# Output projection moved from plain fp32 matmuls to split F32R matmuls, with the split scheduled inside attention and the second-norm loop

A Trainium2 kernel in raw Bass, reviewed for correctness before it was run.

## The reference

~~~python
import math
import jax, jax.numpy as jnp
from jax import lax
import numpy as np
D_MODEL = 1024
BATCH = 1
SEQ = 1024
DEPTH = 1
CHUNK = 64
Q_BLOCK = 128
D_MIX = D_MODEL
LRU_WIDTH = D_MIX // 2
LRU_BLOCKS = 8
LRU_BLOCK_W = LRU_WIDTH // LRU_BLOCKS
CONV_W = 4
LRU_C = 8.0
ATT_WIDTH = D_MIX - LRU_WIDTH
N_HEADS = 4
HEAD_DIM = ATT_WIDTH // (2 * N_HEADS)
V_DIM = 2 * HEAD_DIM
IN_COLS = 2 * LRU_WIDTH + 3 * ATT_WIDTH
N_GROUPS = 4
EXPERTS_PER_GROUP = 4
N_EXPERTS = N_GROUPS * EXPERTS_PER_GROUP
TOP_K_IN_GROUP = 2
D_EXPERT = D_MODEL // 2
EPS = 1e-6
NEG_BIG = -1e30
kernel_name = "hybrid_rglru_diffattn_hiermoe"
def rms_norm(x, g):
    xf = x.astype(jnp.float32)
    y = xf * lax.rsqrt(jnp.mean(xf * xf, axis=-1, keepdims=True) + EPS)
    return (y * g.astype(jnp.float32)).astype(x.dtype)
def alibi_slopes(n_heads):
    return jnp.exp2(-8.0 * jnp.arange(1, n_heads + 1, dtype=jnp.float32) / n_heads)
def causal_depthwise_conv(x, w, b):
    S = x.shape[1]
    xp = jnp.pad(x, ((0, 0), (CONV_W - 1, 0), (0, 0)))
    y = b
    for j in range(CONV_W):
        y = y + xp[:, j:j + S] * w[j]
    return y
def rg_lru(xc, w_a, b_a, w_x, b_x, lam):
    B, S, _ = xc.shape
    f32 = jnp.float32
    xf = xc.astype(f32)
    xb = xf.reshape(B, S, LRU_BLOCKS, LRU_BLOCK_W)
    r = jax.nn.sigmoid(jnp.einsum('bsnc,ncd->bsnd', xb, w_a.astype(f32)).reshape(B, S, LRU_WIDTH) + b_a.astype(f32))
    i = jax.nn.sigmoid(jnp.einsum('bsnc,ncd->bsnd', xb, w_x.astype(f32)).reshape(B, S, LRU_WIDTH) + b_x.astype(f32))
    log_a = -LRU_C * r * jax.nn.softplus(-lam.astype(f32))
    a = jnp.exp(log_a)
    u = jnp.sqrt(-jnp.expm1(2.0 * log_a)) * (i * xf)
    def combine(left, right):
        a1, b1 = left
        a2, b2 = right
        return a1 * a2, a2 * b1 + b2
    _, h = lax.associative_scan(combine, (a, u), axis=1)
    return h.astype(xc.dtype)
def diff_attention(q, k, v, lam, slopes):
    S = q.shape[1]
    f32 = jnp.float32
    scale = HEAD_DIM ** -0.5
    outs = []
    for blk in range(S // Q_BLOCK):
        q0 = blk * Q_BLOCK
        q1 = q0 + Q_BLOCK
        qb = q[:, q0:q1].astype(f32)
        kb = k[:, :q1].astype(f32)
        vb = v[:, :q1].astype(f32)
        s = jnp.einsum('bqhcd,bkhcd->bhcqk', qb, kb) * scale
        tq = jnp.arange(q0, q1)
        tk = jnp.arange(q1)
        dist = jnp.abs(tq[:, None] - tk[None, :]).astype(f32)
        allowed = (tk[None, :] // CHUNK) <= (tq[:, None] // CHUNK)
        bias = jnp.where(allowed[None], -slopes[:, None, None] * dist[None], NEG_BIG)
        p = jax.nn.softmax(s + bias[None, :, None], axis=-1)
        w = p[:, :, 0] - lam * p[:, :, 1]
        outs.append(jnp.einsum('bhqk,bkhe->bqhe', w, vb))
    return jnp.concatenate(outs, axis=1)
def hier_moe(xt, w_rg, b_rg, w_re, b_re, w_g, w_u, w_d):
    f32 = jnp.float32
    xf = xt.astype(f32)
    p_group = jax.nn.softmax(xf @ w_rg.astype(f32) + b_rg.astype(f32), axis=-1)
    g_gate, g_idx = lax.top_k(p_group, 1)
    e_logits = jnp.einsum('td,gde->tge', xf, w_re.astype(f32)) + b_re.astype(f32)
    sel = jnp.take_along_axis(e_logits, g_idx[:, :, None], axis=1)[:, 0]
    p_exp = jax.nn.softmax(sel, axis=-1)
    e_w, e_idx = lax.top_k(p_exp, TOP_K_IN_GROUP)
    e_w = e_w / jnp.sum(e_w, axis=-1, keepdims=True)
    gates = g_gate * e_w
    expert_id = g_idx * EXPERTS_PER_GROUP + e_idx
    dense_gates = jnp.einsum('tk,tke->te', gates, jax.nn.one_hot(expert_id, N_EXPERTS, dtype=f32))
    y = jnp.zeros_like(xf)
    for e in range(N_EXPERTS):
        hid = jax.nn.silu(xt @ w_g[e]) * (xt @ w_u[e])
        y = y + dense_gates[:, e:e + 1] * (hid @ w_d[e]).astype(f32)
    return y.astype(xt.dtype)
def setup_inputs(seed: int = 0) -> dict:
    key = jax.random.key(seed)
    ks = jax.random.split(key, 32)
    f32 = jnp.float32
    L = DEPTH
    def nrm(k, shape, std):
        return std * jax.random.normal(k, shape, f32)
    u = jax.random.uniform(ks[9], (L, LRU_WIDTH), f32, 0.9, 0.999)
    sig = u ** (1.0 / LRU_C)
    lru_lambda = jnp.log(sig) - jnp.log1p(-sig)
    return {
        'x': nrm(ks[0], (BATCH, SEQ, D_MODEL), 1.0),
        'norm1_g': 1.0 + nrm(ks[1], (L, D_MODEL), 0.02),
        'w_in': nrm(ks[2], (L, D_MODEL, IN_COLS), D_MODEL ** -0.5),
        'conv_w': nrm(ks[3], (L, CONV_W, LRU_WIDTH), CONV_W ** -0.5),
        'conv_b': nrm(ks[4], (L, LRU_WIDTH), 0.01),
        'w_gate_a': nrm(ks[5], (L, LRU_BLOCKS, LRU_BLOCK_W, LRU_BLOCK_W), LRU_BLOCK_W ** -0.5),
        'b_gate_a': nrm(ks[6], (L, LRU_WIDTH), 0.01),
        'w_gate_x': nrm(ks[7], (L, LRU_BLOCKS, LRU_BLOCK_W, LRU_BLOCK_W), LRU_BLOCK_W ** -0.5),
        'b_gate_x': nrm(ks[8], (L, LRU_WIDTH), 0.01),
        'lru_lambda': lru_lambda,
        'lru_out_g': 1.0 + nrm(ks[10], (L, LRU_WIDTH), 0.02),
        'q_norm_g': 1.0 + nrm(ks[11], (L, HEAD_DIM), 0.02),
        'k_norm_g': 1.0 + nrm(ks[12], (L, HEAD_DIM), 0.02),
        'lambda_q1': nrm(ks[13], (L, HEAD_DIM), 0.1),
        'lambda_k1': nrm(ks[14], (L, HEAD_DIM), 0.1),
        'lambda_q2': nrm(ks[15], (L, HEAD_DIM), 0.1),
        'lambda_k2': nrm(ks[16], (L, HEAD_DIM), 0.1),
        'sub_norm_g': 1.0 + nrm(ks[17], (L, V_DIM), 0.02),
        'w_out': nrm(ks[18], (L, D_MIX, D_MODEL), D_MIX ** -0.5),
        'norm2_g': 1.0 + nrm(ks[19], (L, D_MODEL), 0.02),
        'w_router_group': nrm(ks[20], (L, D_MODEL, N_GROUPS), D_MODEL ** -0.5),
        'b_router_group': nrm(ks[21], (L, N_GROUPS), 0.01),
        'w_router_expert': nrm(ks[22], (L, N_GROUPS, D_MODEL, EXPERTS_PER_GROUP), D_MODEL ** -0.5),
        'b_router_expert': nrm(ks[23], (L, N_GROUPS, EXPERTS_PER_GROUP), 0.01),
        'w_expert_gate': nrm(ks[24], (L, N_EXPERTS, D_MODEL, D_EXPERT), D_MODEL ** -0.5),
        'w_expert_up': nrm(ks[25], (L, N_EXPERTS, D_MODEL, D_EXPERT), D_MODEL ** -0.5),
        'w_expert_down': nrm(ks[26], (L, N_EXPERTS, D_EXPERT, D_MODEL), D_EXPERT ** -0.5),
    }
def reference(x, norm1_g, w_in, conv_w, conv_b, w_gate_a, b_gate_a, w_gate_x, b_gate_x,
              lru_lambda, lru_out_g, q_norm_g, k_norm_g, lambda_q1, lambda_k1, lambda_q2,
              lambda_k2, sub_norm_g, w_out, norm2_g, w_router_group, b_router_group,
              w_router_expert, b_router_expert, w_expert_gate, w_expert_up, w_expert_down):
    B, S, D = x.shape
    f32 = jnp.float32
    slopes = alibi_slopes(N_HEADS)
    splits = [LRU_WIDTH, 2 * LRU_WIDTH, 2 * LRU_WIDTH + ATT_WIDTH, 2 * LRU_WIDTH + 2 * ATT_WIDTH]
    h = x
    for l in range(DEPTH):
        lambda_init = 0.8 - 0.6 * math.exp(-0.3 * l)
        hn = rms_norm(h, norm1_g[l])
        proj = hn @ w_in[l]
        x_lru, g_lru, q, k, v = jnp.split(proj, splits, axis=-1)
        xc = causal_depthwise_conv(x_lru, conv_w[l], conv_b[l])
        y_lru = rg_lru(xc, w_gate_a[l], b_gate_a[l], w_gate_x[l], b_gate_x[l], lru_lambda[l]) * jax.nn.gelu(g_lru)
        y_lru = rms_norm(y_lru, lru_out_g[l])
        q = rms_norm(q.reshape(B, S, N_HEADS, 2, HEAD_DIM), q_norm_g[l])
        k = rms_norm(k.reshape(B, S, N_HEADS, 2, HEAD_DIM), k_norm_g[l])
        v = v.reshape(B, S, N_HEADS, V_DIM)
        lam = (jnp.exp(jnp.sum(lambda_q1[l].astype(f32) * lambda_k1[l].astype(f32)))
               - jnp.exp(jnp.sum(lambda_q2[l].astype(f32) * lambda_k2[l].astype(f32)))
               + lambda_init)
        o = diff_attention(q, k, v, lam, slopes)
        o = rms_norm(o, sub_norm_g[l]) * (1.0 - lambda_init)
        y_att = o.reshape(B, S, ATT_WIDTH).astype(h.dtype)
        h = h + jnp.concatenate([y_lru.astype(h.dtype), y_att], axis=-1) @ w_out[l]
        hn2 = rms_norm(h, norm2_g[l]).reshape(B * S, D)
        h = h + hier_moe(hn2, w_router_group[l], b_router_group[l], w_router_expert[l],
                         b_router_expert[l], w_expert_gate[l], w_expert_up[l],
                         w_expert_down[l]).reshape(B, S, D)
    return h
_drawn_inputs = setup_inputs
def setup_inputs(seed=0):
    import zlib
    import numpy as np
    out = dict(_drawn_inputs(seed))
    spreads = {}
    factors = {'b_gate_a': 8.0,
     'b_gate_x': 8.0,
     'q_norm_g': 3.499,
     'k_norm_g': 3.623,
     'sub_norm_g': 3.729,
     'norm2_g': 2.805,
     'b_router_group': 23.797,
     'b_router_expert': 8.0}
    for name, (base, spread) in spreads.items():
        noise = np.random.default_rng([zlib.crc32(name.encode()), seed]).standard_normal(out[name].shape)
        drawn = base * np.exp(spread * noise) if base else spread * noise
        out[name] = __import__('jax').numpy.asarray(drawn.astype(out[name].dtype))
    for name, factor in factors.items():
        out[name] = (out[name] * factor).astype(out[name].dtype)
    return out
~~~

## The kernel before

This version passed the check below.

Parts that the change does not touch are left out, as marked.

~~~python
import math
from contextlib import ExitStack
import concourse.bass as bass
from concourse import mybir
F32 = mybir.dt.float32
F32R = mybir.dt.float32r
U32 = mybir.dt.uint32
I32 = mybir.dt.int32
ALU = mybir.AluOpType
ACT = mybir.ActivationFunctionType
AX = mybir.AxisListType
P = 128
EPS = 1e-6
NEG_BIG = -1e30
LAMBDA_INIT = 0.8 - 0.6 * math.exp(-0.3 * 0)
LRU_C = 8.0
CHUNK = 64
def build_block(nc, x, norm1_g, w_in, conv_w, conv_b, w_gate_a, b_gate_a, w_gate_x, b_gate_x,
                lru_lambda, lru_out_g, q_norm_g, k_norm_g, lambda_q1, lambda_k1, lambda_q2, lambda_k2,
                sub_norm_g, w_out, norm2_g, w_router_group, b_router_group, w_router_expert,
                b_router_expert, w_expert_gate, w_expert_up, w_expert_down, out, hn2_dram):
    T, D = x.shape[1], x.shape[2]
    NB = T // P
    KD = D // P
    NG, EPG = b_router_expert.shape[1], b_router_expert.shape[2]
    NE = NG * EPG
    DE = w_expert_gate.shape[3]
    KE = DE // P
    HALF = 512
    NM = 4
    HD = q_norm_g.shape[1]
    NR = NG + NG * EPG
    MAX_TILES = NE + (2 * T - NE) // P
    LIST = MAX_TILES + 1
    RING = 4
    assert D == 1024 and T == 1024 and NM * P == 512 and DE == HALF and LIST <= 32
    BASE = 16512
# ... lines 38 to 52 left out
    XW = 4 + T
# ... lines 54 to 57 left out
    k = at("k", A1 + 4112 + 4096, [P, NM, T])
    xs_a = at("xs_a", A1, [P, NB // 2, D])
    xs_b = at("xs_b", A2, [P, NB // 2, D])
    g1b = at("g1b", A1 + 4112 + 2048, [P, D])
    gg = at("gg", A2, [P, NM, T])
    wraw = at("wraw", A2 + 4096, [P, 2, KD, P])
    wih = at("wih", A2 + 6144, [P, RING, KD, P], F32R)
    wil = at("wil", A2 + 10240, [P, RING, KD, P], F32R)
    xc = at("xc", A2 + 14336, [P, 2, T])
    r = at("r", A2 + 16384, [P, T])
    ig = at("ig", A2 + 17408, [P, T])
    th = at("th", A2 + 18432, [P, 2, T])
    sq = at("sq", A3, [P, 2, HALF])
    rt = at("rt", A3 + 1024, [P, 2, HALF])
    yr = at("yr", A3, [P, T])
    junk = at("junk", A3, [P, D])
    qz = at("qz", A2 + 16384, [P, 2, 2, T])
    pr = at("pr", A0 + 4096, [P, 3, 2, T])
    wT = at("wT", A0 + 10240, [P, 2, T])
    nd = at("nd", A2 + 14336, [P, T])
    ndt = at("ndt", A2 + 15360, [P, T])
    osb = at("osb", A0 + 12288, [P, 2, NB, P])
    osq = at("osq", A0 + 14336, [P, NB, P])
    yatt = at("yatt", A0, [P, NM, T])
    wout = at("wout", A2 + 4096, [P, KD, D])
    xr = at("xr", A3, [P, 2, D])
    g2b = at("g2b", A2 + 12288, [P, D])
    wr = at("wr", A2 + 13312, [P, KD, NR])
    h = at("h", A0 + 4096, [P, 2, D])
    hn2 = at("hn2", A0 + 6144, [P, 2, D])
    hn2T = at("hn2T", A0 + 8192, [P, 2, KD, P])
    junk2 = at("junk2", A2 + 14336, [P, D])
    rc = [A0 + 12288]
    def route(name, shape, dt=F32):
        n = 1
# ... lines 93 to 128 left out
    NC = 4
    KC = KD // NC
# ... lines 131 to 157 left out
    NV = 39
    vc = const("vc", [P, 40])
    CW, CB, BA, BX, LAM, LG, QG, KG, SG = 0, 16, 20, 24, 28, 32, 36, 37, 38
# ... lines 161 to 185 left out
    ps = nc.alloc_psum_tensor("ps", [P, 8, HALF], F32)
    xT_ps = ps[:, 2:4, :].rearrange("p a n -> p (a n)")
    y_ps = ps[:, 4:6, :].rearrange("p a n -> p (a n)")
    with ExitStack() as ctx:
        def sem(name):
            return ctx.enter_context(nc.semaphore(name))
# ... lines 192 to 227 left out
        y_rms = sem("y_rms")
        lru_ready = sem("lru_ready")
        qk_sq = sem("qk_sq")
        qk_mm = sem("qk_mm")
        qk_rms = sem("qk_rms")
        qk_done = sem("qk_done")
        v_evac = sem("v_evac")
        qz_ready = sem("qz_ready")
        qz_zeroed = sem("qz_zeroed")
        s_done = sem("s_done")
        s_biased = sem("s_biased")
        s_nmax = sem("s_nmax")
        p_ready = sem("p_ready")
        w_ready = sem("w_ready")
        t_done = sem("t_done")
        t_evac = sem("t_evac")
        pv_done = sem("pv_done")
        o_evac = sem("o_evac")
        o_ms = sem("o_ms")
        o_pow = sem("o_pow")
        o_normed = sem("o_normed")
        wout_landed = sem("wout_landed")
        xr_landed = [sem(f"xr_landed{i}") for i in range(2)]
        op_done = sem("op_done")
        h_ready = sem("h_ready")
        h_rms = sem("h_rms")
        hn2_ready = sem("hn2_ready")
        h_stored = [sem(f"h_stored{i}") for i in range(2)]
        hn2_stored = [sem(f"hn2_stored{i}") for i in range(2)]
        pad_ready = sem("pad_ready")
        pad_stored = sem("pad_stored")
        xt2_done = sem("xt2_done")
        xt2_evac = sem("xt2_evac")
# ... lines 261 to 289 left out
        NI = NM * NB
        slope = [2.0 ** (-8.0 * (hh + 1) / NM) for hh in range(NM)]
        ORDER = [7, 0, 6, 1, 5, 2, 4, 3]
        def item(t):
            return t // NB, ORDER[t % NB]
        Y_AT = 6
        tslots = []
        for t in range(NI):
            tslots.append(("w", t))
            if t % NB == Y_AT and t >= NB:
                tslots.append(("y", t // NB - 1))
        tslots.append(("y", NM - 1))
        tpos = {s: n for n, s in enumerate(tslots)}
        def unit_columns(u):
            return (u % 2 * NM + u // 2) * P if u < 2 * NM else u * P
        W_EXPERTS = (w_expert_gate, w_expert_up, w_expert_down)
        def part_of(j, c, e):
            rows = (KD, KD, KE)[j] * P // NC
            return W_EXPERTS[j][0, e, c * rows:(c + 1) * rows, :]
        block = ctx.enter_context(nc.Block())
        @block.sync
        def _(sp_):
            def load_unit(u):
# ... lines 313 to 341 left out
            sp_.wait_ge(group_done, 5 * NB)
            sp_.dma_start(wout[:, :, :], w_out[0].rearrange("(k p) n -> p k n", p=P)).then_inc(wout_landed, 16)
            sp_.dma_start(wr[:, :, 0:NG], w_router_group[0].rearrange("(k p) n -> p k n", p=P)).then_inc(wout_landed, 16)
            for gq in range(NG):
                sp_.dma_start(wr[:, :, NG + gq * EPG:NG + (gq + 1) * EPG],
                              w_router_expert[0, gq].rearrange("(k p) n -> p k n", p=P)).then_inc(wout_landed, 16)
            sp_.dma_start(g2b[:, :], norm2_g.to_broadcast([P, D])).then_inc(wout_landed, 16)
            sp_.wait_ge(lru_ready, NM)
            for b in range(2):
                sp_.dma_start(xr[:, b, :], x[0, b * P:(b + 1) * P, :]).then_inc(xr_landed[b], 16)
            sp_.wait_ge(pv_done, NI)
            for j in range(3):
                for c in range(NC):
                    sp_.dma_start(raw[:, j, c, :].rearrange("p (k n) -> p k n", n=(DE, DE, D)[j]),
                                  part_of(j, c, 0).rearrange("(k p) n -> p k n", p=P)).then_inc(we_landed[j][c], 16)
            sp_.wait_ge(pad_ready, 1)
            sp_.dma_start(hn2_dram[T:T + P, :], ysb[:, :]).then_inc(pad_stored, 16)
            for b in range(NB):
                sp_.wait_ge(h_ready, b + 1)
                sp_.dma_start(out[b * P:(b + 1) * P, :], h[:, b % 2, :]).then_inc(h_stored[b % 2], 16)
                if b + 2 < NB:
                    sp_.dma_start(xr[:, b % 2, :], x[0, (b + 2) * P:(b + 3) * P, :]).then_inc(xr_landed[b % 2], 16)
                sp_.wait_ge(hn2_ready, b + 1)
                sp_.dma_start(hn2_dram[b * P:(b + 1) * P, :], hn2[:, b % 2, :]).then_inc(hn2_stored[b % 2], 16)
            def load_matrix(j, e):
                for c in range(NC):
                    sp_.wait_ge(lo_ready[j], e * NC + (c + 1 - NC))
                    src = part_of(j, c, bass.ds(e, 1)).rearrange("o (k p) n -> p (o k) n", p=P) if not isinstance(e, int) \
                        else part_of(j, c, e).rearrange("(k p) n -> p k n", p=P)
                    sp_.dma_start(raw[:, j, c, :].rearrange("p (k n) -> p k n", n=(DE, DE, D)[j]),
                                  src).then_inc(we_landed[j][c], 16)
            load_matrix(0, 1)
            load_matrix(1, 1)
            with sp_.Fori(1, NE - 1) as e:
# ... lines 376 to 383 left out
        def _(pool):
# ... lines 385 to 411 left out
            pool.dma_start(out[T:T + P, :], ysb[:, :]).then_inc(scattered, 16)
            pool.wait_ge(t_done, len(tslots))
            step(nc.gpsimd.memset(below[:], 0.0))
            step(nc.gpsimd.affine_select(out=below[:], in_=below[:], compare_op=ALU.is_gt, fill=-1.0,
# ... lines 416 to 471 left out
        def _(act):
# ... lines 473 to 477 left out
            A = nc.scalar.activation
            def unit_high(u):
                act.wait_ge(w_landed[u % 2], 16 * (u // 2 + 1))
                if u >= RING:
                    act.wait_ge(group_done, 2 * (u - RING) + 2)
                A(wih[:, u % RING, :, :], wraw[:, u % 2, :, :], ACT.Copy).then_inc(w_high, 1)
            for b in range(NB + 2):
                if b < NB:
# ... lines 486 to 490 left out
                if b >= 2:
                    bb = b - 2
                    act.wait_ge(hn_transposed, bb + 1)
                    A(hnTh[:, :, bb * P:(bb + 1) * P], ps[:, 2 * (bb % 3):2 * (bb % 3) + 2, :]
                      .rearrange("p a (k n) -> p (a k) n", n=P), ACT.Copy).then_inc(hnT_act, 1)
                if b >= NB - 1:
                    unit_high(b - NB + 1)
# ... lines 498 to 503 left out
            for u in range(4 * NM + 1):
# ... lines 505 to 508 left out
                if u < 2 * NM:
                    m = u // 2
                    for s in range(2):
                        act.wait_ge(group_done, 2 * u + s + 1)
                        if u % 2 == 0:
                            if m >= 2:
                                act.wait_ge(conv_done, m - 1)
                            A(xlp[:, m % 2, 3 + s * HALF:3 + (s + 1) * HALF], ps[:, (2 * u + s) % 4, :], ACT.Copy).then_inc(lru_evac, 1)
                        else:
                            A(gg[:, m, s * HALF:(s + 1) * HALF], ps[:, (2 * u + s) % 4, :], ACT.Gelu_apprx_tanh).then_inc(lru_evac, 1)
                else:
                    if u == 2 * NM + 2 or u == 2 * NM + 6:
                        act.wait_ge(y_lru, NM)
                        for m in (0, 1) if u == 2 * NM + 2 else (2, 3):
                            if m >= 2:
                                act.wait_ge(y_norm_mm, 2 * m - 2)
                            A(th[:, m % 2, :], gg[:, m, :], ACT.Square).then_inc(y_sq, 1)
                    for j in (2 * u - 4 * NM, 2 * u - 4 * NM + 1):
                        g = 4 * NM + j
# ... lines 528 to 538 left out
                if u % 2 == 0 and 2 <= u <= 2 * NM:
                    m = u // 2 - 1
                    for j in range(4 * m, 4 * m + 4):
                        gi, s = j // 2 % 2, j % 2
                        act.wait_ge(gate_mm, j + 1)
                        if m >= 1:
                            act.wait_ge(y_lru, m)
                        A((r, ig)[gi][:, s * HALF:(s + 1) * HALF], ps[:, 6 + j % 2, :], ACT.Sigmoid,
                          bias=vc[:, (BA, BX)[gi] + m:(BA, BX)[gi] + m + 1]).then_inc(gate_sig, 1)
                    act.wait_ge(gate_sig, 4 * m + 4)
# ... lines 549 to 555 left out
            for s in range(2):
                A(yr[:, s * HALF:(s + 1) * HALF], ps[:, 6 + s, :], ACT.Sqrt, scale=1.0 / (NM * P), bias=eps[:, 0:1]).then_inc(y_rms, 1)
            for b in range(NB):
                act.wait_ge(group_done, 8 * NM + b + 1)
                if b == 0:
                    act.wait_ge(om_ready, NM)
                A(v[:, b, :], ps[:, b % 4, :], ACT.Copy).then_inc(v_evac, 1)
                if b == 2:
                    act.wait_ge(qk_done, 4 * NM)
                    act.wait_ge(qz_zeroed, 1)
                    for hh in range(2):
                        for cc in range(2):
                            sl = slice(64 * cc, 64 * cc + 64)
                            A(qz[sl, hh, cc, :], q[sl, hh, :], ACT.Copy).then_inc(qz_ready, 1)
            for t in range(NI + 3):
                if t < NI:
                    hh, i = item(t)
                    w = P * (i + 1)
                    if t % NB == 1 and 1 <= hh < NM - 1:
                        act.wait_ge(s_done, 2 * NB * hh)
                        for cc in range(2):
                            sl = slice(64 * cc, 64 * cc + 64)
                            A(qz[sl, (hh + 1) % 2, cc, :], q[sl, hh + 1, :], ACT.Copy).then_inc(qz_ready, 1)
                    act.wait_ge(s_nmax, t + 1)
                    for cc in range(2):
                        A(pr[:, t % 3, cc, 0:w], pr[:, t % 3, cc, 0:w], ACT.Exp, scale=slope[hh],
                          bias=nb[:, t, cc:cc + 1], accum_out=sm[:, t, cc:cc + 1]).then_inc(p_ready, 1)
                for kind, tt in ((kd, tt) for kd, tt in tslots
                                 if (kd == "w" and tt == t - 2) or (kd == "y" and tt < NM - 1 and t - 2 == NB * (tt + 1) + Y_AT)
                                 or (kd == "y" and tt == NM - 1 and t == NI + 2)):
                    ti = tpos[(kind, tt)]
                    act.wait_ge(t_done, ti + 1)
                    src = ps[:, 4:6, :].rearrange("p a n -> p (a n)")
                    if kind == "w":
                        w = P * (item(tt)[1] + 1)
                        if tt >= 2:
                            act.wait_ge(pv_done, tt - 1)
                        A(wT[:, tt % 2, 0:w], src[:, 0:w], ACT.Copy).then_inc(t_evac, 1)
                    else:
                        A(yatt[:, tt, :], src, ACT.Copy, scale=lams[:, 6:7]).then_inc(t_evac, 1)
            def mean_square(b):
                act.wait_ge(h_ready, b + 1)
                step(A(junk2[:], h[:, b % 2, :], ACT.Square, accum_out=ss[:, b:b + 1]))
                A(ss[:, b:b + 1], ss[:, b:b + 1], ACT.Sqrt, scale=1.0 / D, bias=eps[:, 0:1]).then_inc(h_rms, 1)
            def transposed_evac(b):
                act.wait_ge(xt2_done, b + 1)
                if b >= 2:
                    act.wait_ge(r_done, b - 1)
                A(hn2T[:, b % 2, :, :], ps[:, 4:6, :].rearrange("p a (k n) -> p (a k) n", n=P), ACT.Copy).then_inc(xt2_evac, 1)
            mean_square(0)
            mean_square(1)
            transposed_evac(0)
            for b in range(2, NB):
                transposed_evac(b - 1)
                mean_square(b)
            transposed_evac(NB - 1)
            def high(j, c, e, used):
                act.wait_ge(we_landed[j][c], e * 16 + 16)
                if used is not None:
                    act.wait_ge(part_used[j], used)
                A(whi[NC * j + c][:].rearrange("p k n -> p (k n)"), raw[:, j, c, :], ACT.Copy).then_inc(hi_ready[j], 1)
            act.wait_ge(op_done, NB)
            act.wait_ge(r_done, NB)
            for b in range(2):
                act.wait_ge(h_stored[b], 16 * NB // 2)
                act.wait_ge(hn2_stored[b], 16 * NB // 2)
            for j in range(3):
                for c in range(NC):
                    if (j, c) == (1, 2):
                        act.wait_ge(route_max, 1)
                        step(A(gexp[:], gexp[:], ACT.Exp))
                        A(edif[:], edif[:], ACT.Exp).then_inc(route_exp, 1)
                    high(j, c, 0, None)
            act.wait_ge(lists_ready, 2)
            nt = act.value_load(tiles_i[0:1, 0:1], min_val=NE, max_val=MAX_TILES)
            def x_evac(count):
                act.wait_ge(mxt_done, count)
                A(xTh[:, :, :].rearrange("p k n -> p (k n)"), xT_ps, ACT.Copy).then_inc(mxt_evac, 1)
            def silu(g):
                act.wait_ge(part_used[0], g * NC + NC)
                A(sil[:], ps[:, 0, :], ACT.Silu).then_inc(sil_ready, 1)
            def h_evac(g):
                act.wait_ge(ht_done, g)
                A(hTh[:, :, :].rearrange("p k n -> p (k n)"), ps[:, 6, :], ACT.Copy).then_inc(ht_evac, 1)
            x_evac(1)
            silu(0)
            x_evac(2)
            with act.Fori(1, nt) as g:
                e = act.value_load(texp_i[0:1, bass.ds(g, 1)], min_val=0, max_val=NE - 1)
                last = act.value_load(tlast_i[0:1, bass.ds(g, 1)], min_val=0, max_val=1)
                first = act.value_load(tfirst_i[0:1, bass.ds(g, 1)], min_val=0, max_val=1)
                with act.If(last != 0):
                    for c in range(NC - 1):
                        high(0, c, e + 1, g * NC + (c + 1))
# ... lines 650 to 665 left out
        def _(dve):
            n = [0]
            V = nc.vector
# ... lines 669 to 672 left out
            def unit_low(u):
                dve.wait_ge(w_high, u + 1)
                V.tensor_tensor(wil[:, u % RING, :, :], wraw[:, u % 2, :, :], wih[:, u % RING, :, :].bitcast(F32),
                                ALU.subtract).then_inc(w_low, 1)
            dve.wait_ge(g1_landed, 16)
            for b in range(NB + 2):
# ... lines 679 to 683 left out
                if b >= 2:
                    bb = b - 2
                    dve.wait_ge(hnT_act, bb + 1)
                    V.tensor_tensor(hnTl[:, :, bb * P:(bb + 1) * P], ps[:, 2 * (bb % 3):2 * (bb % 3) + 2, :]
                                    .rearrange("p a (k n) -> p (a k) n", n=P),
                                    hnTh[:, :, bb * P:(bb + 1) * P].bitcast(F32), ALU.subtract).then_inc(hnT_dve, 1)
                if b >= NB - 1:
                    unit_low(b - NB + 1)
# ... lines 692 to 739 left out
            for u in range(4 * NM + 1):
# ... lines 741 to 746 left out
                if u % 2 == 0 and 2 <= u <= 2 * NM:
# ... lines 748 to 757 left out
                    dve.wait_ge(lru_evac, 4 * m + 4)
                    V.tensor_tensor(gg[:, m, :], gg[:, m, :], xc[:, m % 2, :], ALU.mult).then_inc(y_lru, 1)
                if u >= 2 * NM:
                    for j in (2 * u - 4 * NM, 2 * u - 4 * NM + 1):
# ... lines 762 to 767 left out
                        gain = vc[:, KG:KG + 1] if isk else qgh[:, m:m + 1]
                        V.scalar_tensor_tensor(out=(k if isk else q)[:, m, s * HALF:(s + 1) * HALF], in0=ps[:, (4 * NM + j) % 4, :],
                                               scalar=gain, in1=rt[:, j % 2, :], op0=ALU.mult, op1=ALU.mult).then_inc(qk_done, 1)
            def lru_norm():
                dve.wait_ge(y_rms, 2)
                step(V.reciprocal(yr[:], yr[:]))
                dve.wait_ge(y_sq, NM)
                for m in range(NM):
                    V.scalar_tensor_tensor(out=gg[:, m, :], in0=gg[:, m, :], scalar=vc[:, LG + m:LG + m + 1],
                                           in1=yr[:], op0=ALU.mult, op1=ALU.mult).then_inc(lru_ready, 1)
            lru_norm()
            dve.wait_ge(nd_raw, 1)
            step(V.scalar_tensor_tensor(out=nd[:], in0=ndt[:], scalar=-1.0, in1=ndt[:], op0=ALU.mult, op1=ALU.min))
            step(V.memset(nd[0:CHUNK, T - CHUNK:T], NEG_BIG))
            for t in range(NI + 7):
                if t < NI:
                    hh, i = item(t)
                    w = P * (i + 1)
                    for cc in range(2):
                        dve.wait_ge(s_done, 2 * t + cc + 1)
                        if t >= 3:
                            dve.wait_ge(t_done, tpos[("w", t - 3)] + 1)
                        src = ps[:, 2 * cc:2 * cc + 2, :].rearrange("p a n -> p (a n)")
                        V.tensor_tensor_reduce(out=pr[:, t % 3, cc, 0:w], in0=src[:, 0:w], in1=nd[:, T - w:T], scale=1.0,
                                               scalar=-3e38, op0=ALU.add, op1=ALU.max,
# ... lines 793 to 795 left out
                u = t - 5
                if 0 <= u < NI:
                    dve.wait_ge(pv_done, u + 1)
                    hh, i = item(u)
                    if hh >= 2 and u % NB == 0:
                        dve.wait_ge(t_done, tpos[("y", hh - 2)] + 1)
                    V.tensor_scalar(osb[:, hh % 2, i, :], ps[:, 6 + u % 2, 0:P], ri[:, u, 0:1], None, ALU.mult).then_inc(o_evac, 1)
# ... lines 803 to 807 left out
                u = t - 1
                if 0 <= u < NI:
                    w = P * (item(u)[1] + 1)
                    dve.wait_ge(p_ready, 2 * u + 2)
                    step(V.reciprocal(ri[:, u, :], sm[:, u, :]))
                    step(V.tensor_scalar(ra[:, u:u + 1], ri[:, u, 1:2], neg_lam, sm[:, u, 0:1], ALU.mult, ALU.mult))
                    V.scalar_tensor_tensor(out=pr[:, u % 3, 1, 0:w], in0=pr[:, u % 3, 1, 0:w], scalar=ra[:, u:u + 1],
                                           in1=pr[:, u % 3, 0, 0:w], op0=ALU.mult, op1=ALU.add).then_inc(w_ready, 1)
                u = t - 6
                if 0 <= u < NI and u % NB == NB - 1:
                    hh = u // NB
                    dve.wait_ge(o_pow, hh + 1)
                    V.tensor_tensor(osb[:, hh % 2, :, :], osb[:, hh % 2, :, :],
                                    oss[:, hh % 2, :].unsqueeze(2).to_broadcast([P, NB, P]), ALU.mult).then_inc(o_normed, 1)
            for b in range(NB + 2):
                if b < NB:
                    dve.wait_ge(op_done, b + 1)
                    dve.wait_ge(xr_landed[b % 2], 16 * (b // 2 + 1))
                    if b >= 2:
                        dve.wait_ge(h_stored[b % 2], 16 * (b // 2))
                        dve.wait_ge(hn2_stored[b % 2], 16 * (b // 2))
                        dve.wait_ge(xt2_done, b - 1)
                    src = ps[:, 2 * (b % 2):2 * (b % 2) + 2, :].rearrange("p a n -> p (a n)")
                    V.tensor_tensor(h[:, b % 2, :], src, xr[:, b % 2, :], ALU.add).then_inc(h_ready, 1)
                    dve.wait_ge(h_rms, b + 1)
                    if b == 0:
                        dve.wait_ge(wout_landed, 16 * 7)
                        dve.wait_ge(br_landed, 32)
                    step(V.reciprocal(rs[:, b:b + 1], ss[:, b:b + 1]))
                    V.scalar_tensor_tensor(out=hn2[:, b % 2, :], in0=h[:, b % 2, :], scalar=rs[:, b:b + 1],
                                           in1=g2b[:], op0=ALU.mult, op1=ALU.mult).then_inc(hn2_ready, 1)
                if b >= 2:
                    bb = b - 2
                    dve.wait_ge(r_done, bb + 1)
# ... lines 842 to 861 left out
            first_max(oh2[:], stmp[:], etop2[:])
            V.tensor_tensor(edif[:], etop2[:], etop1[:], ALU.subtract).then_inc(route_max, 1)
            for j, oh in enumerate((oh1, oh2)):
                step(V.tensor_tensor(mm[:, j, :, :].rearrange("p (g e) b -> p b g e", e=EPG),
# ... lines 866 to 920 left out
            def low(j, c, count):
                dve.wait_ge(hi_ready[j], count)
                V.tensor_tensor(wlo[NC * j + c][:].rearrange("p k n -> p (k n)"), raw[:, j, c, :],
                                whi[NC * j + c][:].rearrange("p k n -> p (k n)").bitcast(F32),
                                ALU.subtract).then_inc(lo_ready[j], 1)
            def x_low(count):
                dve.wait_ge(mxt_evac, count)
                V.tensor_tensor(xTl[:, :, :].rearrange("p k n -> p (k n)"), xT_ps,
                                xTh[:, :, :].rearrange("p k n -> p (k n)").bitcast(F32), ALU.subtract).then_inc(mxT_lo, 1)
            def h_low(g):
                dve.wait_ge(ht_evac, g)
                V.tensor_tensor(hTl[:, :, :].rearrange("p k n -> p (k n)"), ps[:, 6, :],
                                hTh[:, :, :].rearrange("p k n -> p (k n)").bitcast(F32), ALU.subtract).then_inc(hT_lo, 1)
            def hidden(g):
                dve.wait_ge(sil_ready, g + 1)
# ... lines 936 to 979 left out
        def _(pe):
            mm_, tr = nc.tensor.matmul, nc.tensor.transpose
            pe.wait_ge(consts_built, 1)
            for b in range(NB):
# ... lines 984 to 987 left out
                for kk in range(KD):
                    last = tr(ps[:, 2 * (b % 3) + kk // 4, kk % 4 * P:(kk % 4 + 1) * P],
                              xs(b)[:, kk * P:(kk + 1) * P], ident[:])
                last.then_inc(hn_transposed, 1)
            pe.wait_ge(vec_landed, 16 * 11)
            tr(ps[:, 7, 0:NV], vrow[0:NV, :], ident[0:NV, 0:NV]).then_inc(vec_transposed, 1)
# ... lines 994 to 1002 left out
            def qk_norm(j):
                pe.wait_ge(qk_sq, j + 1)
                if j >= 2:
                    pe.wait_ge(qk_rms, j - 1)
                mm_(ps[:, 4 + j % 2, :], ones_blk[:], sq[:, j % 2, :], start=True, stop=True).then_inc(qk_mm, 1)
            def gates(m):
                pe.wait_ge(bd_landed, 64)
# ... lines 1010 to 1022 left out
            for u in range(4 * NM):
                pe.wait_ge(w_low, u + 1)
                for s in range(2):
# ... lines 1026 to 1029 left out
                    for kk in range(KD):
                        for w, hx in ((wih, hnTh), (wih, hnTl), (wil, hnTh)):
                            last = mm_(ps[:, g % 4, :], w[:, u % RING, kk, :], hx[:, kk, hs],
                                       start=(kk == 0 and w is wih and hx is hnTh), stop=(kk == KD - 1 and w is wil))
                    last.then_inc(group_done, 1)
                    if g >= 4 * NM + 1:
                        qk_norm(g - 4 * NM - 1)
                if u % 2 == 0 and 2 <= u <= 2 * NM:
                    gates(u // 2 - 1)
                if u == 2 * NM + 5:
# ... lines 1040 to 1045 left out
            for b in range(NB):
                g = 8 * NM + b
                bank_free(g - 4)
                for kk in range(KD):
                    for hx, w in ((hnTh, wih), (hnTh, wil), (hnTl, wih)):
                        last = mm_(ps[:, g % 4, :].rearrange("p (u n) -> p u n", n=P), hx[:, kk, b * P:(b + 1) * P],
                                   w[:, 0:NM, kk, :], start=(kk == 0 and hx is hnTh and w is wih),
                                   stop=(kk == KD - 1 and hx is hnTl))
                last.then_inc(group_done, 1)
            pe.wait_ge(v_evac, NB)
            pe.wait_ge(qk_done, 4 * NM)
            pe.wait_ge(y_rms, 2)
            def projected(b, group):
                for s in range(2):
                    for kk in range(group * NM, group * NM + NM):
                        last = mm_(ps[:, 2 * (b % 2) + s, :], (gg, yatt)[group][:, kk % NM, b * P:(b + 1) * P],
                                   wout[:, kk, s * HALF:(s + 1) * HALF], start=(kk == 0), stop=(kk == KD - 1))
                return last
            for t in range(NI + 4):
                if t < NI:
                    hh, i = item(t)
                    w = P * (i + 1)
                    pe.wait_ge(qz_ready, 2 * hh + 2)
                    for cc in range(2):
                        if t >= 1:
                            pe.wait_ge(s_biased, 2 * (t - 1) + cc + 1)
                        for s in range(0, w, HALF):
                            last = mm_(ps[:, 2 * cc + s // HALF, 0:min(HALF, w - s)], qz[:, hh % 2, cc, i * P:(i + 1) * P],
                                       k[:, hh, s:min(w, s + HALF)], start=True, stop=True)
                        last.then_inc(s_done, 1)
                u = t - 4
                if 0 <= u < NI:
                    hh, i = item(u)
                    pe.wait_ge(t_evac, tpos[("w", u)] + 1)
                    if u >= 2:
                        pe.wait_ge(o_evac, u - 1)
                    for j in range(i + 1):
                        last = mm_(ps[:, 6 + u % 2, 0:P], wT[:, u % 2, j * P:(j + 1) * P], v[:, j, hh * P:(hh + 1) * P],
                                   start=(j == 0), stop=(j == i))
                    last.then_inc(pv_done, 1)
                if t == NI + 3:
                    pe.wait_ge(lru_ready, NM)
                    pe.wait_ge(wout_landed, 16 * 7)
                    pe.wait_ge(s_biased, 2 * NI)
                    projected(0, 0)
                    projected(1, 0)
                for kind, tt in tslots:
                    if not ((kind == "w" and tt == t - 2) or (kind == "y" and tt < NM - 1 and t - 2 == NB * (tt + 1) + Y_AT)
                            or (kind == "y" and tt == NM - 1 and t == NI + 3)):
                        continue
                    ti = tpos[(kind, tt)]
                    if ti >= 1:
                        pe.wait_ge(t_evac, ti)
                    if kind == "w":
                        pe.wait_ge(w_ready, tt + 1)
                    else:
                        pe.wait_ge(o_normed, tt + 1)
                    cols = item(tt)[1] + 1 if kind == "w" else NB
                    for j in range(cols):
                        src = pr[:, tt % 3, 1, j * P:(j + 1) * P] if kind == "w" else osb[:, tt % 2, j, :]
                        last = tr(ps[:, 4 + j // 4, j % 4 * P:(j % 4 + 1) * P], src, ident[:])
                    last.then_inc(t_done, 1)
            pe.wait_ge(t_evac, len(tslots))
            pe.wait_ge(o_evac, NI)
            def logits(b):
                pe.wait_ge(xt2_evac, b + 1)
                if b >= 2:
                    pe.wait_ge(logits_ready, b - 1)
                for kk in range(KD):
                    last = mm_(ps[:, 6 + b % 2, 0:NR], hn2T[:, b % 2, kk, :], wr[:, kk, :],
                               start=(kk == 0), stop=(kk == KD - 1))
                last.then_inc(r_done, 1)
            def second_norm_transposed(b):
                pe.wait_ge(hn2_ready, b + 1)
                if b >= 1:
                    pe.wait_ge(xt2_evac, b)
                for kk in range(KD):
                    last = tr(ps[:, 4 + kk // 4, kk % 4 * P:(kk % 4 + 1) * P], hn2[:, b % 2, kk * P:(kk + 1) * P], ident[:])
                last.then_inc(xt2_done, 1)
            projected(0, 1).then_inc(op_done, 1)
            projected(1, 1).then_inc(op_done, 1)
            second_norm_transposed(0)
            for b in range(2, NB):
                pe.wait_ge(h_ready, b - 1)
                projected(b, 0)
                if b == 2:
                    logits(0)
                second_norm_transposed(b - 1)
                projected(b, 1).then_inc(op_done, 1)
                logits(b - 1)
            second_norm_transposed(NB - 1)
            logits(NB - 1)
            pe.wait_ge(mask_ready, 1)
            pe.wait_ge(h_ready, NB)
            mm_(ps[:, 0, 0:NB * NE], below[:], msum[:].rearrange("p e b -> p (e b)"), start=True, stop=False)
            mm_(ps[:, 0, 0:NB * NE], ones[:], mincl[:].rearrange("p e b -> p (e b)"), start=False, stop=True).then_inc(prefix_done, 1)
            mm_(ps[:, 1, 0:NE], ones[:], mincl[:, :, NB - 1], start=True, stop=True).then_inc(prefix_done, 1)
            for n, (value, bank) in enumerate(((lfrm, 2), (lval, 3))):
                for j in range(2):
                    pe.wait_ge(list_operands, 2 * n + j + 1)
                    for b in range(NB):
                        row = lrow[:, j, b, :] if value is lfrm else lrow[:, j, b, :].bitcast(F32)
                        last = mm_(ps[:, bank, 0:32], row, value[:, j, b, :],
                                   start=(j == 0 and b == 0), stop=(j == 1 and b == NB - 1))
                last.then_inc(list_mm, 1)
            pe.wait_ge(lists_ready, 2)
            nt = pe.value_load(tiles_i[0:1, 0:1], min_val=NE, max_val=MAX_TILES)
            def rows_transposed():
                for kk in range(KD):
                    last = tr(ps[:, 2 + kk // 4, kk % 4 * P:(kk % 4 + 1) * P], xg[:, kk * P:(kk + 1) * P], ident[:])
                last.then_inc(mxt_done, 1)
            pe.wait_ge(gathered, 16)
            rows_transposed()
            def product(j, banks, lhs, count):
                per = (KD, KD, KE)[j] // NC
                for c in range(NC):
                    pe.wait_ge(lo_ready[j], count + c)
                    for kk in range(per):
                        n = c * per + kk
                        for a, w in ((0, whi), (0, wlo), (1, whi)):
                            for s, bank in enumerate(banks):
                                part = w[NC * j + c]
                                rhs = part[:, kk, :] if j < 2 else part[:, s, :]
                                last = mm_(ps[:, bank, :], lhs[a][:, n, :], rhs,
                                           start=(n == 0 and a == 0 and w is whi),
                                           stop=(n == (KD, KD, KE)[j] - 1 and a == 1))
                    last.then_inc(part_used[j], 1)
            def hidden_transposed():
                for f in range(KE):
                    last = tr(ps[:, 6, f * P:(f + 1) * P], hid[:, f * P:(f + 1) * P], ident[:])
                last.then_inc(ht_done, 1)
            pe.wait_ge(mxT_lo, 1)
            product(0, (0,), (xTh, xTl), 1)
# ... lines 1179 to 1197 left out
_NAMES = ['x', 'norm1_g', 'w_in', 'conv_w', 'conv_b', 'w_gate_a', 'b_gate_a', 'w_gate_x', 'b_gate_x',
# ... lines 1199 to 1201 left out
def kernel(**inputs):
# ... lines 1203 to 1208 left out
    for name in _NAMES:
        a = _np.ascontiguousarray(inputs[name])
        arrays[f"in_{name}"] = a
        args.append(nc.dram_tensor(f"in_{name}", a.shape, _mybir.dt.from_np(a.dtype), kind="ExternalInput").ap())
    _, T, D = inputs['x'].shape
    out = nc.dram_tensor("out_rows", (T + 128, D), _mybir.dt.float32, kind="ExternalOutput").ap()
    hn2 = nc.dram_tensor("hn2_rows", (T + 128, D), _mybir.dt.float32, kind="Internal").ap()
# ... lines 1216 to 1219 left out
~~~

## The change

The output projection is rewritten as three F32R products (high×high, high×low, low×high) in place of fp32 matmuls, as the input projection and the experts already are. The weight split runs on ScalarE and VectorE during attention: its high halves take the space of `q` and `k`, and its low halves overwrite `wout` in place. The activation split goes into the old `qz` space, two token blocks deep. The first expert's up and down weight loads move behind the projection because their staging area overlaps the new high halves.

~~~diff
--- before.py
+++ after.py
@@ -79,8 +79,12 @@
     osb = at("osb", A0 + 12288, [P, 2, NB, P])
     osq = at("osq", A0 + 14336, [P, NB, P])
     yatt = at("yatt", A0, [P, NM, T])
     wout = at("wout", A2 + 4096, [P, KD, D])
+    woh = [at(f"woh{kk}", A1 + 4112 + D * kk, [P, D], F32R) for kk in range(KD)]
+    wol = [at(f"wol{kk}", A2 + 4096 + D * kk, [P, D], F32R) for kk in range(KD)]
+    yh = [at(f"yh{gr}", A2 + 16384 + 2048 * gr, [P, 2, NM, P], F32R) for gr in range(2)]
+    yl = [at(f"yl{gr}", A2 + 17408 + 2048 * gr, [P, 2, NM, P], F32R) for gr in range(2)]
     xr = at("xr", A3, [P, 2, D])
     g2b = at("g2b", A2 + 12288, [P, D])
     wr = at("wr", A2 + 13312, [P, KD, NR])
     h = at("h", A0 + 4096, [P, 2, D])
@@ -247,8 +251,12 @@
         o_pow = sem("o_pow")
         o_normed = sem("o_normed")
         wout_landed = sem("wout_landed")
         xr_landed = [sem(f"xr_landed{i}") for i in range(2)]
+        wout_hi = sem("wout_hi")
+        wout_lo = sem("wout_lo")
+        y_hi = [sem(f"y_hi{gr}") for gr in range(2)]
+        y_lo = [sem(f"y_lo{gr}") for gr in range(2)]
         op_done = sem("op_done")
         h_ready = sem("h_ready")
         h_rms = sem("h_rms")
         hn2_ready = sem("hn2_ready")
@@ -299,8 +307,10 @@
             if t % NB == Y_AT and t >= NB:
                 tslots.append(("y", t // NB - 1))
         tslots.append(("y", NM - 1))
         tpos = {s: n for n, s in enumerate(tslots)}
+        WOUT_AT = [2 * NB + 2 + n for n in range(4)] + [2 * NB + 6, 2 * NB + 7, 3 * NB + 2, NI + 1]
+        Y_SPLIT_AT = [3 * NB + 4, 3 * NB + 6]
         def unit_columns(u):
             return (u % 2 * NM + u // 2) * P if u < 2 * NM else u * P
         W_EXPERTS = (w_expert_gate, w_expert_up, w_expert_down)
         def part_of(j, c, e):
@@ -349,12 +359,13 @@
             sp_.wait_ge(lru_ready, NM)
             for b in range(2):
                 sp_.dma_start(xr[:, b, :], x[0, b * P:(b + 1) * P, :]).then_inc(xr_landed[b], 16)
             sp_.wait_ge(pv_done, NI)
-            for j in range(3):
+            def load_first(j):
                 for c in range(NC):
                     sp_.dma_start(raw[:, j, c, :].rearrange("p (k n) -> p k n", n=(DE, DE, D)[j]),
                                   part_of(j, c, 0).rearrange("(k p) n -> p k n", p=P)).then_inc(we_landed[j][c], 16)
+            load_first(0)
             sp_.wait_ge(pad_ready, 1)
             sp_.dma_start(hn2_dram[T:T + P, :], ysb[:, :]).then_inc(pad_stored, 16)
             for b in range(NB):
                 sp_.wait_ge(h_ready, b + 1)
@@ -362,8 +373,10 @@
                 if b + 2 < NB:
                     sp_.dma_start(xr[:, b % 2, :], x[0, (b + 2) * P:(b + 3) * P, :]).then_inc(xr_landed[b % 2], 16)
                 sp_.wait_ge(hn2_ready, b + 1)
                 sp_.dma_start(hn2_dram[b * P:(b + 1) * P, :], hn2[:, b % 2, :]).then_inc(hn2_stored[b % 2], 16)
+            load_first(1)
+            load_first(2)
             def load_matrix(j, e):
                 for c in range(NC):
                     sp_.wait_ge(lo_ready[j], e * NC + (c + 1 - NC))
                     src = part_of(j, c, bass.ds(e, 1)).rearrange("o (k p) n -> p (o k) n", p=P) if not isinstance(e, int) \
@@ -566,9 +579,26 @@
                     for hh in range(2):
                         for cc in range(2):
                             sl = slice(64 * cc, 64 * cc + 64)
                             A(qz[sl, hh, cc, :], q[sl, hh, :], ACT.Copy).then_inc(qz_ready, 1)
+            def wout_high(kk):
+                A(woh[kk][:], wout[:, kk, :], ACT.Copy).then_inc(wout_hi, 1)
+            def y_high(gr, b):
+                if b >= 2:
+                    act.wait_ge(op_done, b - 1)
+                A(yh[gr][:, b % 2, :, :], (gg, yatt)[gr][:, :, b * P:(b + 1) * P], ACT.Copy).then_inc(y_hi[gr], 1)
             for t in range(NI + 3):
+                if t in WOUT_AT:
+                    kk = WOUT_AT.index(t)
+                    act.wait_ge(qz_ready, 2 * NM)
+                    act.wait_ge(wout_landed, 16 * 7)
+                    if kk >= NM:
+                        act.wait_ge(s_done, 2 * NB * (kk - NM + 1))
+                    wout_high(kk)
+                if t in Y_SPLIT_AT:
+                    act.wait_ge(lru_ready, NM)
+                    act.wait_ge(s_done, 2 * NB * (NM - 1))
+                    y_high(0, Y_SPLIT_AT.index(t))
                 if t < NI:
                     hh, i = item(t)
                     w = P * (i + 1)
                     if t % NB == 1 and 1 <= hh < NM - 1:
@@ -601,14 +631,25 @@
                 act.wait_ge(xt2_done, b + 1)
                 if b >= 2:
                     act.wait_ge(r_done, b - 1)
                 A(hn2T[:, b % 2, :, :], ps[:, 4:6, :].rearrange("p a (k n) -> p (a k) n", n=P), ACT.Copy).then_inc(xt2_evac, 1)
+            def y_highs(b):
+                y_high(0, b)
+                y_high(1, b)
+            act.wait_ge(s_done, 2 * NI)
+            act.wait_ge(t_evac, len(tslots))
+            y_high(1, 0)
+            y_high(1, 1)
             mean_square(0)
+            y_highs(2)
             mean_square(1)
+            y_highs(3)
             transposed_evac(0)
             for b in range(2, NB):
                 transposed_evac(b - 1)
                 mean_square(b)
+                if b + 2 < NB:
+                    y_highs(b + 2)
             transposed_evac(NB - 1)
             def high(j, c, e, used):
                 act.wait_ge(we_landed[j][c], e * 16 + 16)
                 if used is not None:
@@ -620,9 +661,9 @@
                 act.wait_ge(h_stored[b], 16 * NB // 2)
                 act.wait_ge(hn2_stored[b], 16 * NB // 2)
             for j in range(3):
                 for c in range(NC):
-                    if (j, c) == (1, 2):
+                    if (j, c) == (1, 0):
                         act.wait_ge(route_max, 1)
                         step(A(gexp[:], gexp[:], ACT.Exp))
                         A(edif[:], edif[:], ACT.Exp).then_inc(route_exp, 1)
                     high(j, c, 0, None)
@@ -778,9 +819,20 @@
             lru_norm()
             dve.wait_ge(nd_raw, 1)
             step(V.scalar_tensor_tensor(out=nd[:], in0=ndt[:], scalar=-1.0, in1=ndt[:], op0=ALU.mult, op1=ALU.min))
             step(V.memset(nd[0:CHUNK, T - CHUNK:T], NEG_BIG))
+            def wout_low(kk):
+                dve.wait_ge(wout_hi, kk + 1)
+                V.tensor_tensor(wol[kk][:], wout[:, kk, :], woh[kk][:].bitcast(F32), ALU.subtract).then_inc(wout_lo, 1)
+            def y_low(gr, b):
+                dve.wait_ge(y_hi[gr], b + 1)
+                V.tensor_tensor(yl[gr][:, b % 2, :, :], (gg, yatt)[gr][:, :, b * P:(b + 1) * P],
+                                yh[gr][:, b % 2, :, :].bitcast(F32), ALU.subtract).then_inc(y_lo[gr], 1)
             for t in range(NI + 7):
+                if t - 1 in WOUT_AT:
+                    wout_low(WOUT_AT.index(t - 1))
+                if t - 1 in Y_SPLIT_AT:
+                    y_low(0, Y_SPLIT_AT.index(t - 1))
                 if t < NI:
                     hh, i = item(t)
                     w = P * (i + 1)
                     for cc in range(2):
@@ -818,8 +870,10 @@
                     hh = u // NB
                     dve.wait_ge(o_pow, hh + 1)
                     V.tensor_tensor(osb[:, hh % 2, :, :], osb[:, hh % 2, :, :],
                                     oss[:, hh % 2, :].unsqueeze(2).to_broadcast([P, NB, P]), ALU.mult).then_inc(o_normed, 1)
+            y_low(1, 0)
+            y_low(1, 1)
             for b in range(NB + 2):
                 if b < NB:
                     dve.wait_ge(op_done, b + 1)
                     dve.wait_ge(xr_landed[b % 2], 16 * (b // 2 + 1))
@@ -828,8 +882,11 @@
                         dve.wait_ge(hn2_stored[b % 2], 16 * (b // 2))
                         dve.wait_ge(xt2_done, b - 1)
                     src = ps[:, 2 * (b % 2):2 * (b % 2) + 2, :].rearrange("p a n -> p (a n)")
                     V.tensor_tensor(h[:, b % 2, :], src, xr[:, b % 2, :], ALU.add).then_inc(h_ready, 1)
+                    if b + 2 < NB:
+                        y_low(0, b + 2)
+                        y_low(1, b + 2)
                     dve.wait_ge(h_rms, b + 1)
                     if b == 0:
                         dve.wait_ge(wout_landed, 16 * 7)
                         dve.wait_ge(br_landed, 32)
@@ -1054,13 +1111,16 @@
                 last.then_inc(group_done, 1)
             pe.wait_ge(v_evac, NB)
             pe.wait_ge(qk_done, 4 * NM)
             pe.wait_ge(y_rms, 2)
-            def projected(b, group):
-                for s in range(2):
+            def projected(b, group, halves=(0, 1)):
+                pe.wait_ge(y_lo[group], b + 1)
+                for s in halves:
                     for kk in range(group * NM, group * NM + NM):
-                        last = mm_(ps[:, 2 * (b % 2) + s, :], (gg, yatt)[group][:, kk % NM, b * P:(b + 1) * P],
-                                   wout[:, kk, s * HALF:(s + 1) * HALF], start=(kk == 0), stop=(kk == KD - 1))
+                        for y, w in ((yh, woh), (yh, wol), (yl, woh)):
+                            last = mm_(ps[:, 2 * (b % 2) + s, :], y[group][:, b % 2, kk % NM, :],
+                                       w[kk][:, s * HALF:(s + 1) * HALF],
+                                       start=(kk == 0 and y is yh and w is woh), stop=(kk == KD - 1 and y is yl))
                 return last
             for t in range(NI + 4):
                 if t < NI:
                     hh, i = item(t)
@@ -1084,9 +1144,9 @@
                                    start=(j == 0), stop=(j == i))
                     last.then_inc(pv_done, 1)
                 if t == NI + 3:
                     pe.wait_ge(lru_ready, NM)
-                    pe.wait_ge(wout_landed, 16 * 7)
+                    pe.wait_ge(wout_lo, NM)
                     pe.wait_ge(s_biased, 2 * NI)
                     projected(0, 0)
                     projected(1, 0)
                 for kind, tt in tslots:
@@ -1106,8 +1166,9 @@
                         last = tr(ps[:, 4 + j // 4, j % 4 * P:(j % 4 + 1) * P], src, ident[:])
                     last.then_inc(t_done, 1)
             pe.wait_ge(t_evac, len(tslots))
             pe.wait_ge(o_evac, NI)
+            pe.wait_ge(wout_landed, 16 * 7)
             def logits(b):
                 pe.wait_ge(xt2_evac, b + 1)
                 if b >= 2:
                     pe.wait_ge(logits_ready, b - 1)
@@ -1121,18 +1182,20 @@
                     pe.wait_ge(xt2_evac, b)
                 for kk in range(KD):
                     last = tr(ps[:, 4 + kk // 4, kk % 4 * P:(kk % 4 + 1) * P], hn2[:, b % 2, kk * P:(kk + 1) * P], ident[:])
                 last.then_inc(xt2_done, 1)
+            pe.wait_ge(wout_lo, KD)
             projected(0, 1).then_inc(op_done, 1)
             projected(1, 1).then_inc(op_done, 1)
             second_norm_transposed(0)
             for b in range(2, NB):
                 pe.wait_ge(h_ready, b - 1)
                 projected(b, 0)
                 if b == 2:
                     logits(0)
+                projected(b, 1, (0,))
                 second_norm_transposed(b - 1)
-                projected(b, 1).then_inc(op_done, 1)
+                projected(b, 1, (1,)).then_inc(op_done, 1)
                 logits(b - 1)
             second_norm_transposed(NB - 1)
             logits(NB - 1)
             pe.wait_ge(mask_ready, 1)
~~~

## The check

The check is the build for the chip, then a run in the instruction-level simulator with its race detector on. The run must end, and the outputs must be finite and agree with the reference within bounds. The ways it can end:

A. it passes
B. a data race: two accesses to the same memory (SBUF, PSUM or DRAM) that nothing orders, a PSUM bank conflict among them
C. a semaphore race: a wait that different increments can meet, or an increment or clear that is not ordered with a wait and can change what the wait sees
D. deadlock or hang: instructions wait on each other for ever, whether the build finds the cycle, the simulator stops, or the run times out
E. NaN or inf turns up in an output or on the way
F. wrong values: finite, but they differ from the reference by more than the check allows
G. a read of memory that was never written or still holds another tile's data, or an access out of bounds
H. the build refuses the kernel: no space, an operand or instruction that the hardware rules do not allow, or a check of the builder such as low-precision accumulation
I. the chip stops the program with an error

## The review, before the run

**Overlays.** `woh[0..3]` covers the four 1024-word rows of `q`, and `woh[4..7]` covers those of `k` (assuming `q` starts at A1+4112, in a hidden line). The last reader of `q` is the ScalarE copy into `qz` at t=17. `qz_ready` counts 4 at the start, then 2 at t=9 and 2 at t=17, which is 8, so `act.wait_ge(qz_ready, 2 * NM)` at t=18 is met and sufficient. `woh[kk]` for kk≥4 lies on `k[:, kk-4, :]`, and its wait on `s_done` is 16, 32, 48, 64: exactly the score matmuls of heads 0 to kk-4. Safe.

`wol[kk]` is `wout[:, kk, :]` itself. ScalarE reads it, `wout_hi` reaches kk+1, then VectorE subtracts in place. `WOUT_AT` = 18–23, 26, 33 is increasing, so index and semaphore count agree. The DMA is covered by ScalarE's `wout_landed` wait of 7×16. Safe.

`yh[0]`/`yl[0]` lie on `qz[:, 0]`, last used by head 2. The wait is `s_done >= 48`, and head 3 uses `qz[:, 1]`. Group 1 waits for `s_done >= 64`, and for all of `t_evac` before reading `yatt`. Safe.

**Reuse of the two-deep halves.** `y_high(gr, b)` for b≥2 waits `op_done >= b-1`, which block b-2 raises on its last matmul of both groups. VectorE's earlier read of `yh` precedes `y_lo`, which PE waited for. `yl` is rewritten only after the new `y_hi`. Safe.

**Staging loads.** `raw` needs 12288 words that are free at `pv_done`. Only the A1 area (12304 words) fits, so matrix 0 should end by A1+4112, where `woh` starts. Matrices 1 and 2 now load after `hn2_ready >= 8`, which follows `op_done >= 8`. `whi` writes also wait for `op_done >= NB`. Safe if that layout holds.

**Deadlock, attention.** VectorE at t waits for work that ScalarE does at the start of t-1. ScalarE gets there after the transposes of item t-4, whose `w_ready` VectorE raised at t-3. The last weight slot, t=33, is inside `range(NI + 3)`, and VectorE's t=34 is inside `range(NI + 7)`. PE at t=35 needs `wout_lo >= 4` and `y_lo[0] >= 2`, raised by t=22 and t=31.

**Deadlock, second loop.** VectorE in block b raises `h_ready`, then waits for `y_hi >= b+3`. ScalarE supplies that after `mean_square(b)`, which needs only that `h_ready`, and after `op_done >= b+1`, already raised. PE needs `y_lo >= b+1`, produced in VectorE's block b-2. Blocks 2..7 are each split once. `transposed_evac(b-1)` needs `second_norm_transposed(b-1)`, which PE issues before the second half of block b. No cycle.

**Moved exponentials.** `route_max` now precedes `high(1, 0)`. VectorE defines `low` only after it raises `route_max`, so it cannot be waiting on `hi_ready` first.

**PSUM.** Each half has its own bank among 0–3. `start` is set only on the first product of kk=0, and `stop` on the last product of kk=7. Transposes use banks 4/5 and logits 6/7, so splitting group 1 around them clears nothing. The Trainium skill's page "PSUM — Partial Sum Buffer" says a starting matmul clears written bits over its own bank only. Reuse waits for `h_ready >= b-1`. Safe.

**Shapes and dtypes.** The stationary operand is [128,128], the moving operand [128,512], and both are F32R written by F32R-output instructions. Every element read has been written.

**Numerics.** Only low×low is dropped, as in the input projection. The router still uses fp32 matmuls, so a changed expert choice is unlikely.

**Least trust.** The `qz` and `q`/`k` areas now stay live until `op_done` reaches 8. A hidden Pool or routing buffer placed there with a weaker wait would race. `raw` already took nearly all of `q`/`k` at `pv_done`, and the visible routing buffers start at A0+12288. `ysb` most plausibly sits elsewhere too, but its address is not shown.

Chances: A 82%, B 6%, C 1%, D 3%, E 1%, F 3%, G 1%, H 2%, I 1%.

Forecast: A.

## The result

The version passed the check.

## Which parts matter

Each of these was run through the same check:

- the change without its part at lines 570 to 611 (from `for t in range(NI + 3):`) of the kernel before: deadlocked ("DeadlockException: Deadlock detected! / simulate(): machine quiescent with 27 timeline(s) still parked — deadlock: /   core 0 I-1103: parked on DeviceAcquire { device: Engine { engine: Activation, component: WAIT_STAGE }, role: OTHER, parts: DeviceParts { mask: 65535, mode: 0 } }")

## Why

The passing run settles that the four chains below hold in the simulator. The code shows how.

**Weight halves over `q` and `k`.** `woh` is written during attention into space the queries and keys used. `act.wait_ge(qz_ready, 2 * NM)` asks for 8. Four copies come at `b == 2`, two at t=9 and two at t=17, so the first weight slot, t=18, follows the last read of `q`.

For kk≥4 the wait `act.wait_ge(s_done, 2 * NB * (kk - NM + 1))` asks for 16, 32, 48 and 64, the score counts that end heads 0 to 3. The last slot must come late. With kk=7 at t=26, ScalarE would wait for item 31's scores. Those need VectorE's trip 30, which needs item 27's transposes, and these need item 27's exponential, later in ScalarE's own order. That would be a cycle (not run). `NI + 1` avoids it.

**The handshake between ScalarE and VectorE.** `wol[kk]` overwrites `wout[:, kk, :]` in place, after `dve.wait_ge(wout_hi, kk + 1)`. VectorE calls this one trip after ScalarE's slot.

The run with a part left out shows the dependence. The named range starts at ScalarE's attention loop, where `wout_high` is called. In code order the holder of `wout_hi` is ScalarE's call in trip 18, and the waiter is VectorE's `wout_low(0)` at the top of trip 19. Without the call VectorE parks there, before item 19's bias step. ScalarE then parks at `act.wait_ge(s_nmax, t + 1)` in its own trip 19. The tool reports an instruction parked on Activation's wait stage, which fits, but it does not name the semaphore or the trip. The line range also reaches the second-norm calls; the first starved wait is the same with or without them.

**Two-deep activation halves.** Block b reuses block b-2's slot. `act.wait_ge(op_done, b - 1)` is met only when PE's last matmul of block b-2 is done, for both groups. ScalarE's own order implies the same, so this wait is a second guard: `y_highs(b)` follows `mean_square(b - 2)`, whose `h_ready` VectorE raises after its own wait for `op_done` at b-1. `yl` follows because VectorE waits for the new `y_hi`.

In the second loop VectorE raises `h_ready` before `y_low(0, b + 2)`. With those two in the other order, at b=0 VectorE would wait for `y_hi` at 3, ScalarE would sit in `mean_square(0)` waiting for `h_ready`, and neither would move (not run).

**Expert staging.** Only `load_first(0)` stays at `pv_done`. The loads of matrices 1 and 2 follow the loop that waits `hn2_ready` up to 8, so all eight projections have finished reading `woh`. Left at the old place they could overwrite it, if `raw` lies as the move implies (not run). ScalarE's expert copies also keep `act.wait_ge(op_done, NB)`.

**PSUM and numbers.** `start` is true only for the first product of kk=0 and `stop` only for the last product of kk=7, per half. Each half has its own bank in 0 to 3, while the transposes use 4 and 5 and the logits 6 and 7. On a chip, leaving out `y is yh and w is woh` would restart the sum inside kk=0 and lose its earlier products (not run).

The evidence does not give the size of the error from dropping low×low, nor the margin to the bounds. The addresses of `q`, `raw` and `ysb` are in omitted lines; beyond what the description of the change says of `q` and the staging area, only the pass speaks for them.

## On a chip

The pass leaves open how closely the chip's F32R products match the simulator's; nothing shown measures this. It also leaves open whether the split and the later loads save time on a chip, for which no timing is shown. The Trainium skill's page "PSUM — Partial Sum Buffer" says that a start flag which clears another group's written bits gives wrong sums with no error on the chip, so a comparison with the reference is still needed there.

## The review in hindsight

The forecast was right. The deciding steps were the counts: `qz_ready` reaching 8 at t=17, one trip before the first weight slot; `s_done` at 16, 32, 48 and 64 against the heads whose rows of `k` are overwritten; and `op_done >= b-1` against the two-deep slots. The walk through the second loop, where VectorE "raises `h_ready`, then waits for `y_hi >= b+3`", is what closes the deadlock question there.

The run with the part left out agrees with the claim that "VectorE at t waits for work that ScalarE does at the start of t-1".

Its doubt about buffers in omitted lines was fair, and it rightly stated the layout of `raw` as a condition. One gap: it checked that slot t=33 is inside both loops but did not say why kk=7 could not sit much earlier. The numerics paragraph gave a likelihood, not a bound.

## What to carry to other kernels

When new work is threaded through a software pipeline, pair every producer call with its consumer by trip number and check that both lists have the same length and order; the run with ScalarE's calls left out deadlocked. When new data is laid over an old buffer, count the semaphore value at the old buffer's last reader and compare it with the wait before the first overwrite. If a load's staging space is reused, check that the load is issued after a wait that the last reader's completion meets.
